# A change to a kernel

A Trainium2 kernel in raw Bass. Each change is traced through the code before it is run; then its result is given, and at the end why.

## The inputs

From the reference program:

~~~python
D_MODEL = 1024
BATCH = 1
SEQ = 256
DEPTH = 2
NORM_EPS = 1e-6
D_FF = 256 * ((8 * D_MODEL // 3 + 255) // 256)
CHUNK = 64
MIX_W = D_MODEL
M_DH = 64
M_W = MIX_W // 4
M_HEADS = M_W // M_DH
R_DH = 64
R_W = MIX_W // 4
R_HEADS = R_W // R_DH
ROPE_BASE = 10000.0
G_DH = 128
G_W = MIX_W - M_W - R_W
G_HEADS = G_W // G_DH
CONV_K = 4
IN_SIZES = (M_W, M_W, M_W, M_W, M_HEADS, M_HEADS,
            R_W, R_W, R_W, R_W,
            G_W, G_W, G_W, G_W, G_HEADS, G_HEADS)
IN_W = sum(IN_SIZES)
D_MIX = D_MODEL
GLA_HEADS = 4
GLA_WIDTH = D_MIX // 2
GLA_DV = GLA_WIDTH // GLA_HEADS
GLA_DK = GLA_DV // 2
GLA_GATE_RANK = 16
GLA_GATE_NORMALIZER = 16.0
SGU_WIDTH = D_MIX - GLA_WIDTH
SGU_GROUPS = 4
SGU_GROUP_DIM = SGU_WIDTH // SGU_GROUPS
SGU_WINDOW = 128
COL_Q = GLA_HEADS * GLA_DK
COL_K = GLA_HEADS * GLA_DK
COL_V = GLA_WIDTH
COL_R = GLA_WIDTH
COL_A = GLA_GATE_RANK
COL_SU = SGU_WIDTH
COL_SV = SGU_WIDTH
PEER_HEADS = 8
PEER_NKEYS = 128
PEER_TOPK = 16
PEER_DQ = 256
def setup_inputs(seed=0):
    out = dict(first_inputs(seed))
    for name, value in second_inputs(seed + 1).items():
        if name != "x":
            out[name + "_2"] = value
    return out
def setup_inputs(seed=0):
    import zlib
    import numpy as np
    out = dict(_drawn_inputs(seed))
    spreads = {}
    factors = {'m_i_bias': 64.0,
     'm_out_norm': 4.452,
     'r_out_norm': 4.469,
     'g_out_norm': 3.413,
     'ffn2_norm': 3.595,
     'b_gate_2': 4.482,
     'gla_norm_g_2': 7.229,
     'sgu_ln_g_2': 7.656,
     'sgu_ln_b_2': 18.335,
     'sgu_b_2': 17.37}
    for name, (base, spread) in spreads.items():
        noise = np.random.default_rng([zlib.crc32(name.encode()), seed]).standard_normal(out[name].shape)
        drawn = base * np.exp(spread * noise) if base else spread * noise
        out[name] = __import__('jax').numpy.asarray(drawn.astype(out[name].dtype))
    for name, factor in factors.items():
        out[name] = (out[name] * factor).astype(out[name].dtype)
    return out
~~~

## The kernel

This version passes the check below. Parts that the changes do not touch are left out, as marked.

~~~python
from contextlib import ExitStack
import numpy as np
import concourse.bass as bass
from concourse import mybir
F32 = mybir.dt.float32
U32 = mybir.dt.uint32
F32R = mybir.dt.float32r
BF16 = mybir.dt.bfloat16
ALU = mybir.AluOpType
ACT = mybir.ActivationFunctionType
AX_X = mybir.AxisListType.X
P = 128
D = 1024
T = 256
NB = T // P
DC = D // P
DEPTH = 2
D_FF = 2816
FT = D_FF // P
SBUF_BASE = 16512
RING = 3
SPLIT = 3
NKEYS = 128
TOPK = 16
PH = 8
HK = PH * TOPK
EPS1 = 1e-6
EPS2 = 1e-5
ALPHA = (2.0 * DEPTH) ** 0.25
# ... lines 30 to 37 stand in the diff
C_ID, C_TRI, C_ONE, C_IOTA = 0, 128, 256, 384
C_N = C_IOTA + 128
C_RET, C_COS, C_SIN, C_N1 = 0, 1024, 1088, 1152
P_FFN1, P_MIX, P_FFN2, P_Y, P_CONV = 0, 8, 16, 24, 32
P_BIAS = P_CONV + 48
P_ALOG = P_BIAS + 12
P_W16 = P_ALOG + 4
P_N = P_W16 + 128
Q_GAIN, Q_BG, Q_SB, Q_K1 = 0, 8, 10, 14
Q_N = Q_K1 + 256
FFN_STAGES = [("xT", 8, 0), ("ffn", 2 * FT, 3 * FT)]
MIX1_STAGES = [("xT", 8, 0), ("small", 1, 0), ("tt0", 4, 4), ("cums", 1, 0), ("tt1", 4, 4), ("rows", 1, 0),
               ("tt2", 4, 4), ("mcols", 1, 0), ("tt3", 4, 4), ("tok0", 2, 4), ("tok1", 2, 4), ("gss", 4, 0),
               ("tok2", 2, 4), ("tok3", 2, 4), ("bM", 2, 0), ("msc", 4, 0), ("mout", 2, 0), ("rtr", 4, 0), ("rsc", 4, 0),
               ("rout", 2, 0), ("gtr", 4, 0), ("bg", 2, 0), ("bb", 2, 0), ("gkk", 4, 0),
               ("inv", 6 * LEVELS - 6, 0), ("gout", 7, 0), ("yT", 8, 0), ("wout", 0, 8)]
LEVEL_ORDER = [[7, 0], [1, 2], [3, 4], [5, 6, 8]]
MIX2_STAGES = [("xT", 8, 0), ("small", 1, 0), ("tt", 4, 4), ("logg", 1, 0)]
for g in range(4):
    MIX2_STAGES += [(f"tok{g}", 2, 4)] + [(f"lvl{n}", 2, 0) for n in LEVEL_ORDER[g]]
MIX2_STAGES += [("gla", 2, 0), ("sgu", 2, 0), ("yT", 8, 0), ("wout", 0, 8)]
# ... lines 59 to 65 stand in the diff
    base, k, j, u = {}, 0, 0, 0
    parts = []
    for l in range(DEPTH):
        parts += [(f"ffn1{l}", FFN_STAGES), (f"mix1{l}", MIX1_STAGES), (f"ffn2{l}", FFN_STAGES)]
    for l in range(DEPTH):
        parts += [(f"mix2{l}", MIX2_STAGES), (f"peer{l}", PEER_STAGES)]
    for part, stages in parts:
        for name, jobs, units in stages:
            base[part, name] = (k, j, u)
            k, u = k + jobs, u + units
            if not units:
                j += jobs
    return base, u
BASE, UNITS = plan()
def build_program(nc, x, stream, consts, consts1, levels, p1, p2, swt, wa, wgu, rows1, rows2, rows3, out):
    ctx = ExitStack()
    with ctx:
        def sem(name):
            return ctx.enter_context(nc.semaphore(name))
        def at(name, place, shape, dt=F32):
            t = nc.alloc_sbuf_tensor_at(name, shape, dt, offset=SBUF_BASE + place)
            return t[tuple(slice(0, n) for n in shape)]
        arena = at("arena", 0, [P, NKEYS * T])
        scratch = at("scratch", 0, [P, NKEYS * T])
        place = 4 * NKEYS * T
        ring = at("ring", place, [P, RING, 1024])
        place += 4 * RING * 1024
        wsp = at("wsp", place, [P, SPLIT, 2, 1024], F32R)
        place += 4 * SPLIT * 2048
        xsp = at("xsp", place, [P, 2, DC, T], F32R)
        back23 = at("back23", place, [P, 2, T])
        place += 16384
        h = at("h", place, [P, NB, D])
        sc1 = at("scores", place, [P, 2048])
        rows = at("rows_sb", place + 8192, [P, 2048])
        oh = at("one_hots", place, [P, OH_SLOTS, 4, 2, NKEYS, 2], BF16)
        selT = at("selT", place + 8192 + 4 * 1280, [P, 5, T], BF16)
        cst = at("cst", place + 16384, [P, C_N])
        iota2 = at("iota2", place + 16384 + 4 * C_TRI, [P, NKEYS, 2], BF16)
        place += 16384 + 4 * C_N
        hsp = at("hsp", place, [P, 2, 2, T], F32R)
        acts = at("acts", place, [P, 4, T])
        back1 = at("back1", place + 4096, [P, T])
        topv = at("topv", place, [P, 2 * PH, TOPK])
        topi = at("topi", place + 1024, [P, 2 * PH, TOPK], U32)
        topf = at("topf", place + 2048, [P, 2 * PH, TOPK])
        posi = at("posi", place + 3072, [P, PH, TOPK], U32)
        posa = at("posa", place + 3584, [P, PH, TOPK], U32)
        pfa = at("pfa", place + 4096, [P, PH, TOPK])
        pfb = at("pfb", place + 4608, [P, PH, TOPK])
        place += 5120
        pr2 = at("pr2", place, [P, DEPTH, Q_N])
        place += -(-4 * DEPTH * Q_N // 32) * 32
        st = at("st", place, [P, 32])
        moments = st[:, 24:28].rearrange("p (b s) -> p b s", b=NB)
        gmx = at("gmx", place + 128, [P, PH])
        mhalf = at("mhalf", place + 160, [P, 1])
        eps1 = at("eps1", place + 192, [P, 1])
        w16 = at("w16", place + 224, [P, 2, 128], F32R)
        back0 = at("back0", place + 1248, [P, T])
        back = (back0, back1, back23[:, 0, :], back23[:, 1, :])
        assert SBUF_BASE + place + 1248 + 1024 <= nc.sbuf_usable_end and SBUF_BASE >= nc.sbuf_base
        W = [ctx.enter_context(nc.psum_tensor(f"work{i}", [P, 512], F32)) for i in range(4)]
        ACC = [ctx.enter_context(nc.psum_tensor(f"acc{i}", [P, 512], F32)) for i in range(4)]
        ident = cst[:, C_ID:C_ID + 128]
# ... lines 131 to 231 left out
        selv = rows[:, 0:3 * 2 * HK].rearrange("p (b s k) -> p b s k", b=NB, s=3)
        cand = rows[:, 768:1024]
        cand2 = rows[:, 1024:1280]
        rest = rows[:, 1920:2048]
        slot_loaded = [sem(f"slot_loaded{i}") for i in range(RING)]
# ... lines 237 to 262 left out
        high_done = sem("high_done")
        low_done = sem("low_done")
# ... lines 265 to 276 left out
        class Group:
            def __init__(self, part, name):
                self.k, self.j, self.u = BASE[part, name]
            def bank(self, q):
                return W[(self.k + q) % 4]
            def claim(self, pe, q, it=0):
                n = (self.k + q) // 4
                if n > 0:
                    pe.wait_ge(bank_free[(self.k + q) % 4], n + it)
            def ready(self, eng, q):
                eng.wait_ge(job_done, self.j + q + 1)
            def ready_unit(self, eng, i, it=0):
                eng.wait_ge(unit_done, self.u + i + 1 + it)
            def free(self, ins, q):
                ins.then_inc(bank_free[(self.k + q) % 4], 1)
            def freed(self, eng, q, it=0):
                eng.wait_ge(bank_free[(self.k + q) % 4], (self.k + q) // 4 + 1 + it)
            def unit(self, pe, i, it=0):
                n = self.u + i
                pe.wait_ge(low_done, n + 1 + it)
                return wsp[:, n % SPLIT, :, :]
        def spills(slot):
            return len([j for j in range(U_FIRST, SPILLED) if j % 4 == slot])
# ... lines 300 to 306 left out
        class Splitter:
            def __init__(self, eng, high):
                self.eng, self.high, self.next = eng, high, 0
            def one(self, n, it=0, body=6):
                src, dst = ring[:, n % RING, :], wsp[:, n % SPLIT, :, :]
                if self.high:
                    self.eng.wait_ge(slot_loaded[n % RING], 16 * (n // RING + 1) + (16 * body // RING) * it)
                    if n >= SPLIT:
                        self.eng.wait_ge(unit_done, n - SPLIT + 1 + body * it)
                    self.eng.activation(dst[:, 0, :], src, ACT.Copy).then_inc(high_done, 1)
                else:
                    self.eng.wait_ge(high_done, n + 1 + body * it)
                    self.eng.tensor_tensor(dst[:, 1, :], src, dst[:, 0, :].bitcast(F32), ALU.subtract)\
                        .then_inc(low_done, 1)
            def upto(self, n):
                while self.next <= min(n, UNITS - 1):
                    self.one(self.next)
                    self.next += 1
# ... lines 325 to 329 left out
        for l in range(DEPTH):
            for part in (f"mix2{l}", f"peer{l}s", f"peer{l}"):
# ... lines 332 to 339 left out
        def _(sp):
# ... lines 341 to 344 left out
            for n in range(RING):
                sp.dma_start(ring[:, n, :], stream[n]).then_inc(slot_loaded[n], 16)
            def load(n, it=0, body=0):
                sp.wait_ge(low_done, n - RING + 1 + body * it)
                sp.dma_start(ring[:, n % RING, :], stream[bass.ds(it * body + n, 1)].rearrange("a p n -> p (a n)"))\
                  .then_inc(slot_loaded[n % RING], 16)
            def loads(a, b):
                rounds = (b - a) // RING
                if rounds > 1:
                    with sp.Fori(0, rounds) as it:
                        for n in range(a, a + RING):
                            load(n, it, RING)
                    a += RING * rounds
                for n in range(a, min(b, UNITS)):
                    load(n)
            def act_out(U, j, q, it=0):
                U.freed(sp, q, (UNITS_BODY // 4) * it)
                if j < U_FIRST:
# ... lines 363 to 366 left out
            def act_back(l, j, it=0):
                if j >= 4:
                    sp.wait_ge(gated, SPILLED * l + j - 3 + it * UNITS_BODY)
                sp.dma_start(back[j % 4], acts_dram[bass.ds(it * UNITS_BODY + j, 1)].rearrange("a p t -> p (a t)"))\
                  .then_inc(back_in[j % 4], 16)
            at_unit = RING
            for l in range(DEPTH):
                U, U2, V = (Group(f"peer{l}", name) for name in ("U", "U2", "V"))
                ahead = 2 * RING
                loads(at_unit, U.u + ahead)
                full = U_FIRST // UNITS_BODY
                with sp.Fori(0, full) as it:
                    for q in range(UNITS_BODY):
                        load(U.u + ahead + q, it, UNITS_BODY)
                        act_out(U, q, q, it)
                for q in range(full * UNITS_BODY, SPILLED):
                    load(U.u + ahead + q)
                    if q < U_FIRST:
                        act_out(U, q, q)
                    else:
                        act_out(U2, q, q - U_FIRST)
                    if q == SPILLED - 1:
                        sp.wait_ge(acts_out, 16 * U_FIRST * (l + 1))
# ... lines 390 to 392 left out
                load(U.u + ahead + SPILLED)
# ... lines 394 to 398 left out
                load(U.u + ahead + SPILLED + 1)
                for j in range(4, 7):
                    act_back(l, j)
                full = (SPILLED - 7) // UNITS_BODY
                with sp.Fori(0, full) as it:
# ... lines 404 to 406 left out
                for q in range(full * UNITS_BODY, SPILLED - 7):
                    load(V.u + ahead + q)
                    act_back(l, q + 7)
                at_unit = V.u + ahead + SPILLED - 7
# ... lines 411 to 417 left out
        def pool_mix1(pool, step, part, l):
# ... lines 419 to 430 left out
            pool.tensor_tensor(ro[:, :, :, 0, :], r4[0], r4[1], ALU.subtract)
# ... lines 432 to 444 left out
                    pool.wait_ge(ev("W_ready"), l + 1)
                if n == 1:
                    for i in range(4):
                        Group(part, "gtr").freed(pool, i)
                    pool.wait_ge(ev("beta_ready"), l + 1)
                    pool.wait_ge(ev("pk_ready"), l + 1)
                    pool.wait_ge(ev("egel_ready"), 2 * l + 2)
                    beta = pk[:, :, 8:12].rearrange("p b h -> p h b").unsqueeze(3).broadcast_to([P, 4, NB, P])
                    pool.tensor_tensor(vb, vt, beta, ALU.mult)
                    step(pool.tensor_tensor(kbe, kt, beta, ALU.mult))
                    pool.tensor_tensor(kbe, kbe, eg.rearrange("p b h -> p h b").unsqueeze(3).broadcast_to([P, 4, NB, P]),
                                       ALU.mult).then_inc(ev("vb_ready"), 1)
                if n == 2:
                    pool.tensor_tensor(kd, kt[:, :, 0, :], el[:, 0, :].unsqueeze(2).broadcast_to([P, 4, P]), ALU.mult)
                    pool.wait_ge(ev("qkn_ready"), 4 * l + 4)
                    pool.wait_ge(ev("egb_ready"), 4 * l + 4)
                    pool.tensor_tensor(qe, cT[:, 0:4, 128:256], egb, ALU.mult).then_inc(ev("kd_ready"), 1)
            serve(pool, ssq[:, 0, :])
            serve(pool, ssq[:, 1, :])
        @block.gpsimd
        def _(pool):
            pool.dma_start(masks, levels.rearrange("n p t -> p n t")).then_inc(const_in, 16)
            pool.dma_start(cst1, consts1).then_inc(const_in, 16)
            pool.dma_start(pr2[:, :, :], p2.rearrange("l p n -> p l n")).then_inc(const_in, 16)
            def load_rows(a, b):
                pool.dma_start(rows[:, 0:a.shape[0]], a.partition_broadcast(P)).then_inc(rows_in, 16)
                pool.dma_start(rows[:, 1024:1024 + b.shape[0]], b.partition_broadcast(P)).then_inc(rows_in, 16)
            step = Chain(pool, pool_step)
            pool.memset(eps1, EPS1)
            step(pool.memset(mhalf, -0.5))
            for l in range(DEPTH):
                serve(pool, st[:, 2:4])
                if l == 0:
                    pool.wait_ge(const_in, 48)
                    load_rows(rows2[0, 0], rows2[0, 1])
                pool_mix1(pool, step, f"mix1{l}", l)
                serve(pool, st[:, 2:4])
            h_added(pool, f"mix1{DEPTH - 1}")
            pool.dma_start(final_row, rows1.partition_broadcast(P)).then_inc(side_in, 16)
            serve(pool, st[:, 2:4])
            serve(pool, moments[:, :, 1:2])
            for l in range(DEPTH):
                pool.wait_ge(side_free, l + 1)
                pool.dma_start(swt_sb, swt[l]).then_inc(side_in, 16)
                pool.dma_start(masks, levels.rearrange("n p t -> p n t")).then_inc(side_in, 16)
                pool.dma_start(wa_sb, wa[l]).then_inc(side_in, 16)
                pool.dma_start(wgu_sb, wgu[l]).then_inc(side_in, 16)
                pool.wait_ge(rows_free, 3 * l + 1)
                load_rows(rows3[l, 0], rows3[l, 1])
                pool.wait_ge(ev("bc_ready"), l + 1)
                for m in range(LEVELS + 1):
                    s = 1 << m
                    if m:
                        pool.wait_ge(ev("lv_exp"), (LEVELS + 1) * l + m)
                    b4, d4 = (a.rearrange("p m (k s) -> p (m k) s", s=2 * s) for a in (bc, dff))
                    mid = b4[:, :, s - 1:s].broadcast_to([P, T // s, s])
                    pool.tensor_tensor(d4[:, :, 0:s], mid, b4[:, :, 0:s], ALU.subtract)
                    pool.tensor_tensor(d4[:, :, s:2 * s], b4[:, :, s:2 * s], mid, ALU.subtract)\
                        .then_inc(ev("diff_ready"), 1)
                serve(pool, bag[:, :, 1:2])
                pool.wait_ge(rows_free, 3 * l + 2)
                load_rows(rows2[2 * l + 1, 0], rows2[2 * l + 1, 1])
                serve(pool, ssq2[:, 0, :])
                serve(pool, ssq2[:, 1, :])
                serve(pool, moments[:, :, 1:2])
# ... lines 510 to 523 stand in the diff
                serve(pool, moments[:, :, 1:2])
            pool.wait_ge(ev("out_ready"), 1)
            pool.dma_start(out.rearrange("(b p) d -> p b d", p=P), h[:, :, :]).then_inc(stored, 16)
            pool.wait_ge(stored, 16)
        @block.tensor
        def _(pe):
            PARTS = ((0, 0), (0, 1), (1, 0))
            def product_unit(G, i, out_, it=0):
                w = G.unit(pe, i, it)
                for c in range(DC):
                    for n, (a, b) in enumerate(PARTS):
                        mm = pe.matmul(out_, lhsT=w[:, a, 128 * c:128 * c + 128], rhs=xsp[:, b, c, :],
                                       start=(c == 0 and n == 0), stop=(c == DC - 1 and n == 2))
                mm.then_inc(unit_done, 1)
            def make_xT(part, src, name, count):
                G = Group(part, name)
                for c in range(DC):
                    G.claim(pe, c)
                    if c == 0:
                        pe.wait_ge(ev(count[0]), count[1])
                    for b in range(NB):
                        mm = pe.transpose(G.bank(c)[:, 128 * b:128 * b + 128], src[:, b, 128 * c:128 * c + 128], ident)
                    mm.then_inc(job_done, 1)
                for c in range(DC - 4, DC):
                    G.freed(pe, c)
            def down_unit(G, i, act, first, last, it=0):
                w = G.unit(pe, i, it)
                for b in range(NB):
                    for m, (pa, pw) in enumerate(PARTS):
                        for n in range(2):
                            mm = pe.matmul(ACC[2 * b + n][:, :], lhsT=act[:, pa, 128 * b:128 * b + 128],
                                           rhs=w[:, pw, 512 * n:512 * n + 512],
                                           start=(first and m == 0), stop=(last and m == 2))
                mm.then_inc(unit_done, 1)
            def ffn(part, n, tiles):
                make_xT(part, xs, "xT", ("xs_ready", n))
                G = Group(part, "ffn")
                def gate_up(t, it=0):
                    i = 3 * t - 1 if t else 0
                    for m in range(2):
                        G.claim(pe, 2 * t + m, it)
                        product_unit(G, i + m, G.bank(2 * t + m)[:, 0:T], 6 * it)
                def down(t, first, last, it=0):
                    pe.wait_ge(act_low, tiles + t + 1 + 2 * it)
                    down_unit(G, min(3 * t + 4, 3 * FT - 1), hsp[:, t % 2, :, :], first, last, 6 * it)
                gate_up(0)
                gate_up(1)
                acc_claim(pe, part)
                down(0, True, False)
                gate_up(2)
                down(1, False, False)
                with pe.Fori(0, (FT - 4) // 2) as it:
                    for t in (3, 4):
                        gate_up(t, it)
                        down(t - 1, False, False, it)
                gate_up(FT - 1)
                down(FT - 2, False, False)
                down(FT - 1, False, True)
            def out_projection(part, n):
                make_xT(part, y, "yT", ("y_ready", n))
                G = Group(part, "wout")
                acc_claim(pe, part)
                for c in range(DC):
                    down_unit(G, c, xsp[:, :, c, :], c == 0, c == DC - 1)
            def token_group(part, g):
                G = Group(part, f"tok{g}")
# ... lines 590 to 601 left out
            def mix1(part, l):
# ... lines 603 to 654 left out
                def spread(name, src, first, n):
                    G = Group(part, name)
                    for q in range(2):
                        G.claim(pe, q)
                        for i in range(2):
                            r = first + 2 * q + i
                            mm = pe.matmul(G.bank(q)[:, T * i:T * i + T],
                                           lhsT=ident[0:n, r:r + 1].to_broadcast([n, P]), rhs=src[0:n, :],
# ... lines 663 to 771 left out
            def mix2(part, l):
# ... lines 773 to 793 left out
                def level_products(n):
# ... lines 795 to 801 left out
                    for odd in range(2):
# ... lines 803 to 805 left out
                        for m in range(2):
                            for b, (src, dst) in enumerate(pairs):
                                c = 128 * (len(pairs) * m + b)
                                mm = pe.matmul(G.bank(odd)[:, c:c + 128], lhsT=ks[s, m, 128 * src:128 * src + 128],
                                               rhs=qs[s, m, 128 * dst:128 * dst + 128], start=True, stop=True)
# ... lines 811 to 838 left out
            def peer(part, l):
# ... lines 840 to 858 left out
                G = Group(part, "U")
                with pe.Fori(0, U_FIRST // UNITS_BODY) as it:
# ... lines 861 to 863 left out
                for q in range(U_FIRST // UNITS_BODY * UNITS_BODY, U_FIRST):
# ... lines 865 to 867 left out
                for b in range(NB):
                    G.claim(pe, b)
                    pe.wait_ge(ev("sel_ready"), NB * (l + 1))
                    for s in range(3):
                        mm = pe.transpose(G.bank(b)[:, 128 * s:128 * s + 128], selv[:, b, s, :], ident)
# ... lines 873 to 875 left out
                for q in range(U_FIRST, NKEYS):
                    U2.claim(pe, q - U_FIRST)
                    product_unit(U2, q - U_FIRST, U2.bank(q - U_FIRST)[:, 0:T])
                    for g in range(groups_behind(q - 1), groups_behind(q)):
                        n = GROUPS * l + g
# ... lines 881 to 889 left out
                pe.wait_ge(g_moved, GROUPS * (l + 1))
                G = Group(part, "V")
                def value_unit(i, first, last, it=None):
                    n = 0 if it is None else it
                    pe.wait_ge(act_low, n * 6 + (TILES + NKEYS * l + i + 1))
                    down_unit(G, i, hsp[:, i % 2, :, :], first, last, 6 * n)
                value_unit(0, True, False)
                value_unit(1, False, False)
                with pe.Fori(0, 20) as it:
# ... lines 899 to 907 left out
            for l in range(DEPTH):
                mix2(f"mix2{l}", l)
                peer(f"peer{l}", l)
        @block.scalar
        def _(act):
# ... lines 913 to 937 left out
            def ffn(part, l, gain, before):
# ... lines 939 to 956 left out
                with act.Fori(0, (FT - 4) // 2) as it:
# ... lines 958 to 963 left out
                split.next = G.u + 3 * (FT - 1)
# ... lines 965 to 969 left out
            def mix1(part, l):
# ... lines 971 to 974 left out
                for q in range(16):
# ... lines 976 to 978 left out
                    src = G.bank(q % 4)[:, 0:T]
                    if q < 4:
                        G.free(act.activation(mqk[:, q, :], src, ACT.Copy, scale=0.125 if q < 2 else 1.0), q % 4)
                    else:
                        G.free(act.activation(cin[:, q - 4, 3:3 + T], src, ACT.Copy), q % 4)
# ... lines 984 to 1068 left out
                for job, dst, scale in ((0, u0, 1.0), (2, wT, -1.0), (3, S1, 1.0)):
                    G.ready(act, job)
                    G.free(act.activation(dst.rearrange("p h t -> p (h t)"), G.bank(job)[:, :], ACT.Copy, scale=scale), job)
# ... lines 1072 to 1117 left out
            def peer(part, l):
# ... lines 1119 to 1130 left out
                G, U2 = Group(part, "U"), Group(part, "U2")
                with act.Fori(0, U_FIRST // UNITS_BODY) as it:
# ... lines 1133 to 1137 left out
                split.next = G.u + U_FIRST // UNITS_BODY * UNITS_BODY + 3
                for b in range(NB):
                    act.wait_ge(ev("smx_ready"), NB * l + b + 1)
                    act.activation(selv[:, b, 2, :], selv[:, b, 2, :], ACT.Exp).then_inc(ev("smx_exp"), 1)
                for q in range(U_FIRST // UNITS_BODY * UNITS_BODY, U_FIRST):
# ... lines 1143 to 1145 left out
                V = Group(part, "V")
                def stage(j, it=0):
                    act.wait_ge(gated, it * 6 + (SPILLED * l + min(j, SPILLED - 1) + 1))
# ... lines 1149 to 1151 left out
                    if j == 1:
                        act.wait_ge(gated_last, (NKEYS - SPILLED) * (l + 1))
# ... lines 1154 to 1157 left out
                for q in range(U_FIRST, NKEYS):
                    i = q - U_FIRST
# ... lines 1160 to 1166 left out
                    for g in range(groups_behind(q - 1), groups_behind(q)):
                        if g == 0:
                            act.wait_ge(acts_out, 16 * U_FIRST * (l + 1))
                        act.wait_ge(g_done, GROUPS * l + g + 1)
# ... lines 1171 to 1174 left out
                with act.Fori(0, 20) as it:
# ... lines 1176 to 1178 left out
                split.next = G.u + 123
# ... lines 1180 to 1191 left out
            for l in range(DEPTH):
                mix2(f"mix2{l}", l)
                peer(f"peer{l}", l)
        @block.vector
        def _(dve):
# ... lines 1197 to 1199 left out
            lows = [0]
            def xsp_lows(part, name, gain):
                G = Group(part, name)
                for c in range(DC):
                    lows[0] += 1
                    dve.wait_ge(xsp_high, lows[0])
                    G.free(stt(xsp[:, 1, c, :], G.bank(c)[:, 0:T], 1.0 if gain is None else gain[:, c:c + 1],
                               xsp[:, 0, c, :].bitcast(F32), ALU.mult, ALU.subtract), c)
# ... lines 1208 to 1237 left out
            def ffn(part, l, gain, tiles):
# ... lines 1239 to 1246 left out
                def low(t, it=0):
                    G.freed(dve, 2 * t + 1, it)
                    dve.wait_ge(act_high, tiles + t + 1 + 2 * it)
                    tt(hsp[:, t % 2, 1, :], prod[:, t % 2, :], hsp[:, t % 2, 0, :].bitcast(F32), ALU.subtract)\
# ... lines 1251 to 1255 left out
                with dve.Fori(0, (FT - 4) // 2) as it:
# ... lines 1257 to 1261 left out
                split.next = G.u + 3 * (FT - 1)
# ... lines 1263 to 1267 left out
            def head_norm(w, gate, dst, sqb, ss):
                w, s, gate, dst = (a.rearrange("p (h d) -> p h d", h=4) for a in (w, sqb[:, 0:256], gate, dst))
# ... lines 1270 to 1273 left out
                return tt(dst, w, gate, ALU.mult)
            summed = [0]
            def head_norms(G, q, d, eps, dst, gate, buf, ss):
# ... lines 1277 to 1280 left out
                for b in range(NB):
                    w, o, g, y_ = (a.rearrange("p (h d) -> p h d", h=4)
                                   for a in (buf[b][:, 0:4 * d], G.bank(q + b)[:, 0:4 * d], gate(b), dst(b)))
# ... lines 1284 to 1289 left out
            def mix1(part, l):
# ... lines 1291 to 1293 left out
                tt(w16[:, 1, :], pr1[:, l, P_W16:P_W16 + 128], w16[:, 0, :].bitcast(F32), ALU.subtract)\
# ... lines 1295 to 1308 left out
                stt(cg[:, :, 0:4], g16[:, :, 4:8], 0.0, lsg[:, 2, :, 0:4], ALU.min, ALU.subtract)
# ... lines 1310 to 1312 left out
                for q in range(12):
                    split.upto(Group(part, "tt0").u + q + 6)
                    if q == 0:
# ... lines 1316 to 1320 left out
                        tt(el, gl, cs[:, :, 4:8], ALU.subtract).then_inc(ev("gcols_ready"), 1)
                        tt(pk[:, :, 0:4], g16[:, :, 0:4], cs[:, :, 0:4], ALU.subtract)
# ... lines 1323 to 1339 left out
                    for tap in range(4):
                        w = pr1[:, l, P_CONV + 4 * q + tap:P_CONV + 4 * q + tap + 1]
                        src = cin[:, q, tap:tap + T]
                        if tap == 0:
                            step(ts(cT[:, q, :], src, w, None, ALU.mult))
                        elif tap < 3:
                            step(stt(cT[:, q, :], src, w, cT[:, q, :], ALU.mult, ALU.add))
                        else:
                            stt(cT[:, q, :], src, w, cT[:, q, :], ALU.mult, ALU.add).then_inc(ev("conv_done"), 1)
# ... lines 1349 to 1362 left out
                for q in range(2):
                    G.ready(dve, q)
                    for i in range(2):
                        a = 2 * q + i
                        ts(ew[:, a, 0:256], G.bank(q)[:, T * i:T * i + T], pk[:, 0, a:a + 1], 0.0,
                           ALU.subtract, ALU.max)
                        ins = ts(ew[:, a, 256:384], G.bank(q)[:, T * i + 128:T * i + T], pk[:, 1, a:a + 1], 0.0,
                                 ALU.subtract, ALU.max)
# ... lines 1371 to 1402 left out
                for q in range(2):
                    G.ready(dve, q)
                    dve.wait_ge(ev("egb_ready"), 4 * l + 2 * q + 2)
                    for i in range(2):
                        for b in range(NB):
                            a = 2 * q + i
                            ins = ts(dec[:, a, b, :], G.bank(q)[:, T * i + 128 * b:T * i + 128 * b + 128],
                                     pk[:, b, 4 + a:5 + a], 0.0, ALU.subtract, ALU.min)
# ... lines 1411 to 1431 left out
                tt(WI, ident.unsqueeze(1).broadcast_to([P, 8, P]), EL, ALU.subtract).then_inc(ev("W_ready"), 1)
                for half in range(2):
                    G.ready(dve, half)
                    G.free(tt(TI[:, 4 * half:4 * half + 4, :], ident.unsqueeze(1).broadcast_to([P, 4, P]),
                              G.bank(half)[:, :].rearrange("p (a t) -> p a t", a=4), ALU.subtract), half)
                for n in range(1, LEVELS):
                    for q, buf in ((1, TI), (2, WI)):
                        if n == LEVELS - 1 and q == 1:
                            continue
                        for half in range(2):
# ... lines 1442 to 1448 left out
                            G.free(tt(b2, b2, G.bank(job)[:, :], ALU.subtract), job)
# ... lines 1450 to 1461 left out
            def layer_norm(n):
# ... lines 1463 to 1471 left out
                for b in range(NB):
                    hb = h[:, b, :]
                    ins = stt(hb, hb, moments[:, b, 0:1], rows[:, 0:1024], ALU.subtract, ALU.mult)
# ... lines 1475 to 1483 left out
            def mix2(part, l):
                xsp_lows(part, "xT", None)
                dve.wait_ge(ev("wa_high"), l + 1)
                tt(w16[:, 1, :], wa_sb.rearrange("p c n -> p (c n)"), w16[:, 0, :].bitcast(F32), ALU.subtract)\
# ... lines 1488 to 1500 left out
                for m in range(2):
                    ins = dve.tensor_tensor_scan(bc[:, m, :], zg[:, m, :], lg[:, m, :], 0.0, ALU.add, ALU.subtract)
# ... lines 1503 to 1519 left out
                        else:
                            mask = lvl(n).unsqueeze(1).broadcast_to([P, 4, P]).bitcast(U32)
                            G.free(dve.copy_predicated(at_[:, odd], mask, o), odd)
                            G.freed(dve, odd)
                level(0)
                split.upto(K[0].u + 3)
                level(1)
                split.upto(K[1].u + 2)
                gather(LEVELS)
                gather(0)
                level(2)
                split.upto(K[2].u + 2)
                for n in (1, 3):
                    gather(n)
                    gather(n + 1)
                    level(n + 2)
                    split.upto(K[2].u + 2 * n + 1)
                    level(n + 3)
                    split.upto(K[2].u + (6 if n == 1 else 9))
                gather(5)
                level(7)
                gather(6)
                dve.tensor_copy(st[:, 29:30], ident[:, 0:1]).then_inc(ev("at_ready"), 1)
                G = Group(part, "lvl8")
                for odd in range(2):
                    G.ready(dve, odd)
                    G.free(dve.tensor_copy(off[:, 2 * odd:2 * odd + 2, :].rearrange("p h t -> p (h t)"),
                                           G.bank(odd)[:, 0:256]), odd)
                for g in range(1, 4):
                    K[g].freed(dve, 0)
                    K[g].freed(dve, 1)
                dve.wait_ge(rows_in, 32 * (3 * l + 2))
                v2 = [tok2[:, b, 1536:2048] for b in range(NB)]
                for b in range(NB):
                    ins = dve.bn_stats(bst[:, b, :], v2[b])
                step(ins)
                for b in range(NB):
                    ins = dve.bn_aggr(bag[:, b, :], bst[:, b, :])
                step(ins)
                ts(bag[:, :, 1:2], bag[:, :, 1:2], EPS2, None, ALU.add).then_inc(ev("square_ready"), 1)
                for b in range(NB):
                    ins = stt(v2[b], v2[b], bag[:, b, 0:1], rows[:, 0:512], ALU.subtract, ALU.mult)
                step(ins)
                asked[0] += 1
                dve.wait_ge(ev("rsqrt_ready"), asked[0])
                for b in range(NB):
                    ins = stt(v2[b], v2[b], bag[:, b, 1:2], rows[:, 1024:1536], ALU.mult, ALU.add)
                step(ins)
                dve.memset(st[:, 31:32], 0.0).then_inc(rows_free, 1)
                dve.wait_ge(side_in, 16 + 64 * (l + 1))
                dve.memset(swt_sb[64:128, :, 0:64], 0.0).then_inc(ev("sgv_ready"), 1)
                G = Group(part, "gla")
                step(head_norms(G, 0, 128, EPS2, lambda b: y[:, b, 0:512], lambda b: tok2[:, b, 512:1024],
                                (hh2, sq2), ssq2))
                G = Group(part, "sgu")
                for b in range(NB):
                    G.ready(dve, b)
                    for i in range(4):
                        c = slice(128 * i, 128 * i + 128)
                        ins = stt(y[:, b, 512 + 128 * i:640 + 128 * i], G.bank(b)[:, c], pr2[:, l, Q_SB + i:Q_SB + i + 1],
                                  tok2[:, b, 1024 + 128 * i:1152 + 128 * i], ALU.add, ALU.mult)
                    G.free(ins, b)
                    G.freed(dve, b)
                dve.memset(st[:, 30:31], 0.0).then_inc(ev("y_ready"), 1)
                xsp_lows(part, "yT", yg[:, l, :])
# ... lines 1585 to 1596 stand in the diff
                split.upto(U.u + 2)
                for q in range(4):
                    Group(part, "score").freed(dve, q)
                for b in range(NB):
                    for i in range(PH):
                        for m in range(2):
# ... lines 1603 to 1613 stand in the diff
                    step(ts(posa, posi, 4, None, ALU.logical_shift_right))
                    step(ts(posi, posi, 15, None, ALU.bitwise_and))
                    step(dve.tensor_copy(pfa, posa))
                    step(dve.tensor_copy(pfb, posi))
                    io16 = iota[:, 0:TOPK].unsqueeze(1).broadcast_to([P, TOPK, TOPK])
                    c3 = cand.rearrange("p (a c) -> p a c", a=TOPK)
                    for i in range(PH):
                        for m, place in ((0, pfa), (1, pfb)):
# ... lines 1622 to 1627 stand in the diff
                        .then_inc(ev("smx_ready"), 1)
                    dve.wait_ge(ev("smx_ready"), NB * l + b + 1)
                for b in range(NB):
                    g3 = selv[:, b, 2, :].rearrange("p (h k) -> p h k", h=PH)
                    dve.wait_ge(ev("smx_exp"), NB * l + b + 1)
                    step(dve.tensor_reduce(gmx[:, 0:PH], g3, AX_X, ALU.add))
                    step(dve.reciprocal(gmx[:, 0:PH], gmx[:, 0:PH]))
# ... lines 1635 to 1642 stand in the diff
                    t = slice(128 * b, 128 * b + 128)
                    S.ready(dve, b)
                    dve.tensor_copy(selT[:, 0:2, t], S.bank(b)[:, 0:256].rearrange("p (s t) -> p s t", s=2))
                    g = S.bank(b)[:, 256:384]
                    step(dve.tensor_copy(selT[:, 2, t], g))
                    step(tt(rest, g, selT[:, 2, t], ALU.subtract))
                    step(dve.tensor_copy(selT[:, 3, t], rest))
                    step(tt(rest, rest, selT[:, 3, t], ALU.subtract))
                    step(dve.tensor_copy(selT[:, 4, t], rest))
                    S.free(dve.memset(st[:, 31:32], 0.0), b)
                def spread(g, m):
                    return selT[:, m, 4 * g:4 * g + 4].rearrange("p (a t) -> p a t", a=2).unsqueeze(2)                        .broadcast_to([P, 2, NKEYS, 2])
                def one_hot(g):
                    n = GROUPS * l + g
                    if g >= OH_SLOTS:
                        dve.wait_ge(g_done, n - OH_SLOTS + 1)
                    slot = oh[:, g % OH_SLOTS]
                    for m in range(2):
                        ins = tt(slot[:, m], iota2.unsqueeze(1).broadcast_to([P, 2, NKEYS, 2]), spread(g, m), ALU.is_equal)
                    ins.then_inc(oh_equal, 1)
                def gate_parts(g):
                    n = GROUPS * l + g
                    dve.wait_ge(oh_equal, n + 1)
                    slot = oh[:, g % OH_SLOTS]
                    for m in (2, 3, 1):
                        ins = tt(slot[:, m], slot[:, 1], spread(g, {1: 2, 2: 3, 3: 4}[m]), ALU.mult)
                    ins.then_inc(oh_ready, 1)
                one_hot(0)
                for q in range(U_FIRST + 1, NKEYS):
                    for g in range(groups_behind(q - 1), groups_behind(q)):
                        if g + 1 < GROUPS:
                            one_hot(g + 1)
                        gate_parts(g)
                    split.upto(U.u + q + 1)
                U2 = Group(part, "U2")
                V = Group(part, "V")
                def gate(j, it=0):
                    dve.wait_ge(back_in[j % 4], 16 * len([i for i in range(SPILLED) if i % 4 == j % 4]) * l
                                + 16 * (j // 4 + 1) + 48 * it)
                    a = arena[:, bass.ds(it * (12 * T) + j * T, T)]
                    tt(a, a, back[j % 4], ALU.mult).then_inc(gated, 1)
                def gate_last(j):
                    U2.freed(dve, j - U_FIRST)
                    a = arena[:, j * T:j * T + T]
                    tt(a, a, acts[:, j % 4, :], ALU.mult).then_inc(gated_last, 1)
                def low(j, it=0):
                    dve.wait_ge(act_high, it * 12 + (TILES + NKEYS * l + j + 1))
                    tt(hsp[:, j % 2, 1, :], arena[:, bass.ds(it * (12 * T) + j * T, T)],
                       hsp[:, j % 2, 0, :].bitcast(F32), ALU.subtract).then_inc(act_low, 1)
                dve.wait_ge(g_moved, GROUPS * (l + 1))
                gate(0)
                gate(1)
                low(0)
                split.upto(V.u + 1)
                for j in range(SPILLED, NKEYS):
                    gate_last(j)
                low(1)
                split.upto(V.u + 2)
                gate(2)
                with dve.Fori(0, 10) as it:
                    for j in range(2, 14):
                        gate(j + 1, it)
                        low(j, it)
                        split.one(V.u + j + 1, it, 12)
                split.next = V.u + 123
                for j in range(122, 128):
                    if j + 1 < SPILLED:
# ... lines 1710 to 1732 left out
            for l in range(DEPTH):
                mix2(f"mix2{l}", l)
                peer(f"peer{l}", l)
# ... lines 1736 to 1766 left out
def lay_out(v):
    units = np.empty((UNITS, P, 1024), np.float32)
    first = {n: u for n, (_, _, u) in BASE.items()}
    def put(part, name, a, i=0, step=1):
        u = first[part, name] + i
# ... lines 1772 to 1785 left out
    for l in range(DEPTH):
# ... lines 1787 to 1809 left out
        put(f"peer{l}", "tt", columns(v["peer_wq_2"][l]))
        u = v["peer_u_2"][l].reshape(NKEYS, NKEYS, DC, P)
        u = u.transpose(1, 3, 2, 0).reshape(NKEYS, P, 1024)
        put(f"peer{l}", "U", u[:U_FIRST])
        put(f"peer{l}", "U2", u[U_FIRST:])
        put(f"peer{l}", "V", v["peer_v_2"][l].reshape(NKEYS, NKEYS, D).transpose(1, 0, 2))
# ... lines 1816 to 1841 left out
~~~

## The check

Each version is built for the chip and then run in the instruction-level simulator with its race detector on. The run must end, and the outputs must be finite and agree with the reference within bounds. A version can fail by a data race, a semaphore race, a deadlock, NaN or inf, wrong values, a read of memory that it has not written, or a refusal by the build. The simulator fills memory that was never written with NaN and refuses most reads of bytes that still belong to an earlier tile.

## Change 1, to the kernel above

~~~diff
--- before.py
+++ after.py
@@ -30,8 +30,7 @@
 LOWEST = -3.0e38
 LEVELS = 7
 UNITS_BODY = 12
-U_FIRST = 62
-POOL_LOWS = 60
+U_FIRST = 82
 SPILLED = 126
 OH_SLOTS = 3
 GROUPS = T // 4
@@ -59,7 +58,7 @@
 PEER_STAGES = [("xT", 8, 0), ("tt", 16, 16), ("score", 4, 0), ("U", U_FIRST, U_FIRST), ("selT", 2, 0),
                ("U2", NKEYS - U_FIRST, NKEYS - U_FIRST), ("V", 0, NKEYS)]
 def groups_behind(q):
-    return min(GROUPS, max(0, q - U_FIRST))
+    return min(GROUPS, max(0, -(-GROUPS * (q - U_FIRST) // (SPILLED - U_FIRST))))
 def inverse_job(n, q, half):
     return half if n == 0 else 2 + 6 * (n - 1) + 2 * (1 if n == LEVELS - 1 and q == 2 else q) + half
 def plan():
@@ -510,14 +509,6 @@
                 pool.wait_ge(ev("ln_ready"), 2 * l + 2)
                 pool.dma_start(saved, h).then_inc(h_saved, 16)
                 pool.wait_ge(h_saved, 16 * (l + 1))
-                U = Group(f"peer{l}", "U")
-                first = U.u + 3
-                pool.wait_ge(low_done, first)
-                with pool.Fori(0, POOL_LOWS // RING) as it:
-                    for n in range(first, first + RING):
-                        pool.wait_ge(high_done, n + 1 + RING * it)
-                        dst = wsp[:, n % SPLIT, :, :]
-                        pool.tensor_tensor(dst[:, 1, :], ring[:, n % RING, :], dst[:, 0, :].bitcast(F32), ALU.subtract)                            .then_inc(low_done, 1)
                 pool.wait_ge(g_done, GROUPS * (l + 1))
                 pool.dma_start(h, saved).then_inc(h_back, 16)
                 load_rows(rows2[2 * l + 2, 0], rows2[2 * l + 2, 1])
@@ -1585,12 +1576,15 @@
                 split.upto(Group(part, "wout").u + DC + 1)
                 add_to_h(part, (Group(part, "wout"), DC - 1), 1.0, ALPHA)
                 layer_norm(3 * l + 2)
-            def top16(vals, idx, src, tmp):
+            def top16(vals, idx, src, tmp, lows):
                 step(dve.max(vals[:, 0:8], src))
                 step(dve.max_index(idx[:, 0:8], vals[:, 0:8], src))
                 step(dve.match_replace(tmp, vals[:, 0:8], src, LOWEST))
+                if lows == 2:
+                    split.upto(split.next)
                 step(dve.max(vals[:, 8:16], tmp))
                 step(dve.max_index(idx[:, 8:16], vals[:, 8:16], tmp))
+                split.upto(split.next)
             def peer(part, l):
                 xsp_lows(part, "xT", None)
                 U = Group(part, "U")
@@ -1603,11 +1597,11 @@
                             c = 128 * m
                             src = ACC[i // 2][:, 256 * (i % 2) + c:256 * (i % 2) + c + 128] if b == 0 \
                                 else sc1[:, 256 * i + c:256 * i + c + 128]
-                            top16(topv[:, 2 * i + m, :], topi[:, 2 * i + m, :], src, cand[:, 0:128])
+                            top16(topv[:, 2 * i + m, :], topi[:, 2 * i + m, :], src, cand[:, 0:128], 1)
                         c3 = cand.rearrange("p (a c) -> p a c", a=TOPK)
                         step(tt(c3, topv[:, 2 * i, :].unsqueeze(2).broadcast_to([P, TOPK, TOPK]),
                                 topv[:, 2 * i + 1, :].unsqueeze(1).broadcast_to([P, TOPK, TOPK]), ALU.add))
-                        top16(selv[:, b, 2, 16 * i:16 * i + 16], posi[:, i, :], cand, cand2)
+                        top16(selv[:, b, 2, 16 * i:16 * i + 16], posi[:, i, :], cand, cand2, 2)
                     if b == 0:
                         dve.memset(st[:, 31:32], 0.0).then_inc(acc_free, 1)
                     step(dve.tensor_copy(topf, topi))
@@ -1622,6 +1616,7 @@
                             step(tt(c3, place[:, i, :].unsqueeze(2).broadcast_to([P, TOPK, TOPK]), io16, ALU.is_equal))
                             step(tt(c3, c3, topf[:, 2 * i + m, :].unsqueeze(1).broadcast_to([P, TOPK, TOPK]), ALU.mult))
                             step(dve.tensor_reduce(selv[:, b, m, 16 * i:16 * i + 16], c3, AX_X, ALU.add))
+                            split.upto(split.next)
                     g3 = selv[:, b, 2, :].rearrange("p (h k) -> p h k", h=PH)
                     step(dve.tensor_copy(gmx[:, 0:PH], g3[:, :, 0:1].rearrange("p h k -> p (h k)")))
                     tt(g3, g3, gmx[:, 0:PH].unsqueeze(2).broadcast_to([P, PH, TOPK]), ALU.subtract)\
@@ -1635,8 +1630,6 @@
                     tt(g3, g3, gmx[:, 0:PH].unsqueeze(2).broadcast_to([P, PH, TOPK]), ALU.mult)\
                         .then_inc(ev("sel_ready"), 1)
                     dve.wait_ge(ev("sel_ready"), NB * l + b + 1)
-                split.next = U.u + 3 + POOL_LOWS
-                dve.wait_ge(low_done, split.next)
                 split.upto(U.u + U_FIRST + 1)
                 S = Group(part, "selT")
                 for b in range(NB):
~~~

### Trace

1. The hunks, in order.
   - Hunk 1: `U_FIRST` goes from 62 to 82 and `POOL_LOWS` goes. This touches the U, U2 and selT job counts, banks W[0..3], and the acts spill counts.
   - Hunk 2: `groups_behind` is rescaled. It drives one_hot, gate_parts and `g_done`.
   - Hunk 3: the Pool engine loses the loop writing `wsp[:, n % SPLIT, 1, :]` and incrementing `low_done`, with its waits on `low_done` and `high_done`.
   - Hunk 4: `top16` gains `lows` and calls `split.upto(split.next)` once, or twice for `lows == 2`.
   - Hunk 5: the calls pass 1 and 2.
   - Hunk 6: one `split.upto(split.next)` per pass of the `(i, m)` one-hot sum loop.
   - Hunk 7: `split.next = U.u + 3 + POOL_LOWS` and the `low_done` wait go; `split.upto(U.u + U_FIRST + 1)` stays.

2. Do banks and job numbers still line up? U has 82 jobs, selT 2, U2 46: 130 in all, as 62 + 2 + 66 = 130. Since 82 and 62 are both 2 mod 4, selT and U2 start on the same banks as before. U, U2 and V all carry units, so `j` does not move for them. `BASE` recomputes the unit offsets; U plus U2 is 128 units in both. This closes.

3. Does `groups_behind` cover 64 groups? GROUPS = 256 // 4 = 64. At q = 82 it gives 0; at q = 83, -(-64 // 44) = 2; at q = 84, 3; at q = 104, 32; at q = 126, 64; at q = 127, min gives 64. DVE walks q = 83..127 over `range(groups_behind(q - 1), groups_behind(q))`, so groups 0..63 each occur once. PE and ScalarE start at q = 82, where the range from `groups_behind(81)` = 0 to 0 is empty. All three engines share one sequence, which closes the count.

4. Do the spills count right? On SP, `full = U_FIRST // UNITS_BODY` = 6, so q = 0..71 go in the loop, then q = 72..125 follow, with `act_out(U, q, q)` for q < 82 and U2 after. The wait `16 * U_FIRST * (l + 1)` follows the constant. Lines 363 to 366 are left out, so the increment in `act_out` is not visible; no suspicion rests on it.

5. Who writes the low halves now? All `low_done` increments of the printed code come from the DVE Splitter: `tensor_tensor(dst[:, 1, :], src, dst[:, 0, :]..., ALU.subtract).then_inc(low_done, 1)`, after `wait_ge(high_done, n + 1 + body * it)`. Operands are in SBUF and of the same dtypes as on Pool, and both inputs start at partition 0, so the Vector quadrant hazard does not arise. The write to `wsp` is ordered after the PE read of unit n - 3 because ScalarE's high waits `unit_done` n - SPLIT + 1 first. That closes the data order.

6. How many units does each added call advance? `upto(n)` receives the value of `split.next` once, so `while self.next <= min(n, UNITS - 1)` runs a single trip. Each call handles one unit.
   - Per b, 16 `top16` calls with `lows` 1 give 16 units.
   - Per b, 8 calls with `lows` 2 give 16 units.
   - The one-hot loop gives PH × 2 = 16 units; its line is indented inside `for m, place`.
   - That is 48 per b and 96 for NB = 2.
   
   After `split.upto(U.u + 2)`, `split.next` is U.u + 3. Call number k therefore handles unit U.u + 2 + k: call 1 is U.u + 3, call 48 is U.u + 50, call 96 is U.u + 98.

7. Does that overrun U? U holds units U.u..U.u + 81. Calls from number 80 on take U2 units, U.u + 82 and later. The old code ran ahead only to U.u + 3 + 60 - 1 = U.u + 62 before `sel_ready`, which fits the old ScalarE loop of 60 units plus 3 exactly. The question is whether ScalarE supplies highs that far ahead of selection.

8. ScalarE's side: `with act.Fori(0, U_FIRST // UNITS_BODY)` makes 6 trips of 12, and the printed line after it is `split.next = G.u + U_FIRST // UNITS_BODY * UNITS_BODY + 3`, that is U.u + 75. So highs through U.u + 74 are issued by the loop's end. The loop body is left out, but the printed restart point fixes the count. The next printed lines are
   `act.wait_ge(ev("smx_ready"), NB * l + b + 1)` for b = 0 and 1, each followed by the Exp on `selv[:, b, 2, :]`. Only after both comes `for q in range(72, 82)`, where further highs are possible. The Trainium skill states that ScalarE's queue is strict FIFO, so no later high passes those waits.

9. DVE's side for l = 0. At b = 0, calls 1..48 need highs through U.u + 50, all within ScalarE's loop. PE consumes U units in its own loop, needing `low_done`, which DVE gives as it goes; SP refills the ring after `low_done`. This part flows. Then `smx_ready` becomes 1 and, when its loop ends, ScalarE passes the b = 0 wait.

10. At b = 1, call 49 takes U.u + 51. The first 32 calls of this b come from `top16`, so call 72 (the 24th) takes U.u + 74, the last high available. Call 73, the 25th of b = 1 and still inside `top16`, takes U.u + 75: DVE does `wait_ge(high_done, U.u + 76)`. `high_done` stands at U.u + 75.

11. Can anything lift `high_done` further? Only ScalarE increments it in the printed code, and it stands at `smx_ready` >= 2. The second increment of `smx_ready` is the `tt(g3, g3, gmx...)` of b = 1, which DVE issues after the remaining top16 calls and after all 16 one-hot passes of b = 1. DVE's program order puts call 73 before it. ScalarE waits on DVE and DVE on ScalarE.

12. Would a longer ScalarE lead avoid it? Even so, high U.u + 85 waits `unit_done` U.u + 83, a U2 product, and PE issues U2 after the selT transposes, which wait `sel_ready`, incremented by DVE after selection. Call 83 would then stall, again in b = 1 (its third one-hot pass). So the cycle exists a second way.

13. Does anything fail earlier? mix1, ffn and mix2 are unchanged apart from `U_FIRST`, and the removed Pool loop leaves Pool waiting on `g_done`, which only becomes another victim. The stall arises in the first peer layer on every schedule, since it rests on counts and not timing. The forecast is a hang: DVE at `high_done`, ScalarE at `smx_ready`.

Verdict before the run: it deadlocks (chance of passing: 4 in 100).

### Result

The version deadlocked.

~~~text
DeadlockException: Deadlock detected!
simulate(): machine quiescent with 47 timeline(s) still parked — deadlock:
  core 0 I-16171: parked on SemWait { wait: SyncWait { sync_type: semaphore, id: 188, ant_name: Some("smx_ready"), wait_mode: sem_ge_imm, wait_value: Some(2), wait_reg: None }, receive_overhead_ns: 8 }
  core 0 I-1923: parked on SemWait { wait: SyncWait { sync_type: semaphore, id: 123, ant_name: Some("g_done"), wait_mode: sem_ge_imm, wait_value: Some(64), wait_reg: None }, receive_overhead_ns: 8 }
  core 0 I-20427: parked on SemWait { wait: SyncWait { sync_type: semaphore, id: 136, ant_name: Some("high_done"), wait_mode: sem_ge_imm, wait_value: Some(464), wait_reg: None }, receive_overhead_ns: 7 }
  core 0 I-414: parked on SemWait { wait: SyncWait { sync_type: semaphore, id: 137, ant_name: Some("low_done"), wait_mode: sem_ge_imm, wait_value: Some(464), wait_reg: None }, receive_overhead_ns: 0 }
[cut]
~~~

## Trying a fix

Steps 6, 8, 10 and 11 hold: U.u is 388, so `high_done` 464 is unit 463, U.u + 75, asked for while ScalarE is parked on `smx_ready` 2. The added calls need an upper bound: the last unit whose high precedes that wait, U.u + 74.

~~~diff
--- before.py
+++ after.py
@@ -1577,17 +1577,18 @@
                 add_to_h(part, (Group(part, "wout"), DC - 1), 1.0, ALPHA)
                 layer_norm(3 * l + 2)
-            def top16(vals, idx, src, tmp, lows):
+            def top16(vals, idx, src, tmp, lows, last):
                 step(dve.max(vals[:, 0:8], src))
                 step(dve.max_index(idx[:, 0:8], vals[:, 0:8], src))
                 step(dve.match_replace(tmp, vals[:, 0:8], src, LOWEST))
                 if lows == 2:
-                    split.upto(split.next)
+                    split.upto(min(split.next, last))
                 step(dve.max(vals[:, 8:16], tmp))
                 step(dve.max_index(idx[:, 8:16], vals[:, 8:16], tmp))
-                split.upto(split.next)
+                split.upto(min(split.next, last))
             def peer(part, l):
                 xsp_lows(part, "xT", None)
                 U = Group(part, "U")
                 split.upto(U.u + 2)
+                last = U.u + U_FIRST // UNITS_BODY * UNITS_BODY + 2
                 for q in range(4):
                     Group(part, "score").freed(dve, q)
@@ -1598,9 +1599,9 @@
                             src = ACC[i // 2][:, 256 * (i % 2) + c:256 * (i % 2) + c + 128] if b == 0 \
                                 else sc1[:, 256 * i + c:256 * i + c + 128]
-                            top16(topv[:, 2 * i + m, :], topi[:, 2 * i + m, :], src, cand[:, 0:128], 1)
+                            top16(topv[:, 2 * i + m, :], topi[:, 2 * i + m, :], src, cand[:, 0:128], 1, last)
                         c3 = cand.rearrange("p (a c) -> p a c", a=TOPK)
                         step(tt(c3, topv[:, 2 * i, :].unsqueeze(2).broadcast_to([P, TOPK, TOPK]),
                                 topv[:, 2 * i + 1, :].unsqueeze(1).broadcast_to([P, TOPK, TOPK]), ALU.add))
-                        top16(selv[:, b, 2, 16 * i:16 * i + 16], posi[:, i, :], cand, cand2, 2)
+                        top16(selv[:, b, 2, 16 * i:16 * i + 16], posi[:, i, :], cand, cand2, 2, last)
                     if b == 0:
                         dve.memset(st[:, 31:32], 0.0).then_inc(acc_free, 1)
@@ -1617,5 +1618,5 @@
                             step(tt(c3, c3, topf[:, 2 * i + m, :].unsqueeze(1).broadcast_to([P, TOPK, TOPK]), ALU.mult))
                             step(dve.tensor_reduce(selv[:, b, m, 16 * i:16 * i + 16], c3, AX_X, ALU.add))
-                            split.upto(split.next)
+                            split.upto(min(split.next, last))
                     g3 = selv[:, b, 2, :].rearrange("p (h k) -> p h k", h=PH)
                     step(dve.tensor_copy(gmx[:, 0:PH], g3[:, :, 0:1].rearrange("p h k -> p (h k)")))
~~~

With `last` at U.u + 74, the first 72 calls split units and the other 24 do nothing. ScalarE's loop needs lows only to U.u + 71, so it reaches both `smx_ready` waits and DVE supplies them. `split.upto(U.u + U_FIRST + 1)` then takes U.u + 75 to U.u + 83. The remaining risk is the denser `groups_behind` schedule, whose `g_done` waits on DVE reach back only to earlier q, and left-out lines of ScalarE's loops. Chance of passing: 85 in 100.

The patched version passed the check.

The run confirms the bound: both peer layers finish and the outputs agree (the patched version was not run on a chip). The patch cures the fault, since DVE no longer asks for U.u + 75 before `sel_ready`. It gives up the last 24 low slots of `b` = 1, so U.u + 75 to U.u + 83 are split after selection. Placing ScalarE's loop over q = 72..81 before its `smx_ready` waits would not be enough alone: by step 12 the unbounded calls would still ask for U.u + 85 in `b` = 1.

## Why change 1 failed

The rule comes from the code: a wait whose increment lies behind it in a cycle never ends. The Trainium skill's page on hangs lists unsatisfiable semaphore waits among the causes of a kernel hang, so a chip would hang too (not run). Before the change, DVE split no U unit past U.u + 2 until both `sel_ready` increments. Pool's 60 lows, U.u + 3 to U.u + 62, matched the highs that ScalarE issues in its five trips of 12.

The trace in hindsight. Steps 6, 8, 10 and 11 decided it and hold. Step 1 wrongly lists selT's job count among those that change: it stays 2, as step 2 says, and only selT's start moves. Step 8 relies on a loop body left out, bounded by the printed restart line; the message's count settles that doubt. Step 12's second cycle was not run: its high U.u + 85 waits for `unit_done` to count unit U.u + 82, the first of U2. The patched version cannot reach it, since its added calls stop at U.u + 74.

To carry over. When split work moves into another engine's program, count how far the producer gets before its next wait that depends, directly or through other engines, on the consumer's later program, and check that the consumer asks for no more before the increment on which that wait depends.
